# A change to a kernel

A Trainium2 kernel in Tile for eight cores. Each change is traced through the code before it is run; then its result is given, and at the end why.

## The inputs

From the reference program:

~~~python
D_MODEL = 1024
BATCH = 1
SEQ = 512
DEPTH = 2
D_MIX = D_MODEL
RET_HEADS = 8
RET_DK = 64
RET_DV = 64
RET_CHUNK = 128
ROPE_BASE = 10000.0
NSA_HEADS = 8
NSA_KV_HEADS = 2
NSA_GROUP = NSA_HEADS // NSA_KV_HEADS
NSA_DH = 64
CMP_BLOCK = 32
CMP_STRIDE = 16
CMP_HIDDEN = 4 * NSA_DH
SLC_BLOCK = 64
SLC_TOPN = 16
WINDOW = 512
Q_BLOCK = 128
D_FF = 2816
CONV_WIDTH = 3
RMS_EPS = 1e-6
SEL_FORCE = 1e3
NEG_INF = -1e30
IN_SPLITS = (RET_HEADS * RET_DK, RET_HEADS * RET_DK, RET_HEADS * RET_DV, RET_HEADS * RET_DV, NSA_HEADS * NSA_DH, 6 * NSA_KV_HEADS * NSA_DH, 3 * NSA_HEADS)
IN_COLS = 2 * RET_HEADS * RET_DK + 2 * RET_HEADS * RET_DV + NSA_HEADS * NSA_DH + 6 * NSA_KV_HEADS * NSA_DH + 3 * NSA_HEADS
kernel_name = 'hybrid_retnet_nsa_convffn_sandwich'
_drawn_inputs = setup_float32
def setup_float32(seed: int = 0) -> dict:
    key = jax.random.key(0)
    ks = jax.random.split(key, 24)
    nrm = lambda k, shape, s: jax.random.normal(k, shape, jnp.float32) * s
    gain = lambda k: 1.0 + 0.05 * jax.random.normal(k, (DEPTH, D_MODEL), jnp.float32)
    L = CMP_BLOCK * NSA_DH
    return {
        'x': nrm(ks[0], (BATCH, SEQ, D_MODEL), 1.0),
        'ln_mix_pre': gain(ks[1]),
        'ln_mix_post': gain(ks[2]),
        'ln_ffn_pre': gain(ks[3]),
        'ln_ffn_post': gain(ks[4]),
        'w_in': nrm(ks[5], (DEPTH, D_MODEL, IN_COLS), D_MODEL ** -0.5),
        'w_out': nrm(ks[6], (DEPTH, D_MIX, D_MODEL), D_MIX ** -0.5),
        'cmp_k_pos': nrm(ks[7], (DEPTH, CMP_BLOCK, NSA_DH), 0.1),
        'cmp_k_w1': nrm(ks[8], (DEPTH, L, CMP_HIDDEN), L ** -0.5),
        'cmp_k_b1': nrm(ks[9], (DEPTH, CMP_HIDDEN), 0.01),
        'cmp_k_w2': nrm(ks[10], (DEPTH, CMP_HIDDEN, NSA_DH), CMP_HIDDEN ** -0.5),
        'cmp_k_b2': nrm(ks[11], (DEPTH, NSA_DH), 0.01),
        'cmp_v_pos': nrm(ks[12], (DEPTH, CMP_BLOCK, NSA_DH), 0.1),
        'cmp_v_w1': nrm(ks[13], (DEPTH, L, CMP_HIDDEN), L ** -0.5),
        'cmp_v_b1': nrm(ks[14], (DEPTH, CMP_HIDDEN), 0.01),
        'cmp_v_w2': nrm(ks[15], (DEPTH, CMP_HIDDEN, NSA_DH), CMP_HIDDEN ** -0.5),
        'cmp_v_b2': nrm(ks[16], (DEPTH, NSA_DH), 0.01),
        'ffn_w_up': nrm(ks[17], (DEPTH, D_MODEL, 2 * D_FF), D_MODEL ** -0.5),
        'ffn_conv_w': nrm(ks[18], (DEPTH, CONV_WIDTH, 2 * D_FF), CONV_WIDTH ** -0.5),
        'ffn_conv_b': nrm(ks[19], (DEPTH, 2 * D_FF), 0.01),
        'ffn_w_down': nrm(ks[20], (DEPTH, D_FF, D_MODEL), D_FF ** -0.5),
    }
def setup_float32(seed=0):
    import zlib
    import numpy as np
    out = dict(_drawn_inputs(seed))
    spreads = {}
    factors = {'cmp_k_pos': 6.716,
     'cmp_k_b1': 64.0,
     'cmp_k_b2': 64.0,
     'cmp_v_b1': 8.0,
     'cmp_v_b2': 4.471,
     'ffn_conv_b': 4.197}
    for name, (base, spread) in spreads.items():
        noise = np.random.default_rng([zlib.crc32(name.encode()), seed]).standard_normal(out[name].shape)
        drawn = base * np.exp(spread * noise) if base else spread * noise
        out[name] = jnp.asarray(drawn.astype(out[name].dtype))
    for name, factor in factors.items():
        out[name] = (out[name] * factor).astype(out[name].dtype)
    return out
def setup_inputs():
    return {k: jnp.asarray(v).astype(jnp.bfloat16) for k, v in setup_float32(0).items()}
~~~

## The kernel

This version passes the check below. Parts that the changes do not touch are left out, as marked.

~~~python
import ml_dtypes
import numpy as np
import concourse.bass as bass
from concourse import mybir
BF = mybir.dt.bfloat16
F32 = mybir.dt.float32
ACT = mybir.ActivationFunctionType
ALU = mybir.AluOpType
AX = mybir.AxisListType
D = 1024
T = 512
EPS = 1e-6
NEG = -1e30
LNEXP = "natural_log_exp_and_others"
GELU = "gelu_apprx_tanh_and_others"
# ... lines 16 to 35 stand in the diff
    return {"x": (None, ("core_a", "core_b", "hbm"), None)}
def host_tables():
    half = 32
    inv = 1.0 / (10000.0 ** np.linspace(0.0, 1.0, half))
    ang = inv[:, None] * np.arange(T)[None, :]
    c64 = np.concatenate([np.cos(ang), np.cos(ang)], 0)
    s64 = np.concatenate([-np.sin(ang), np.sin(ang)], 0)
    lg = np.log(1.0 - 2.0 ** (-5.0 - np.arange(8)))[:, None, None]
    up, down = np.exp(lg * np.arange(T)), 0.125 * np.exp(-lg * np.arange(T))
    rope = np.stack([np.concatenate([a * up, a * down], 1) for a in (c64[None], s64[None])], 2)
    ident = np.eye(128)
    perm = np.zeros((128, 128))
    for m in range(128):
        base, d = (m // 64) * 64, m % 64
        perm[base + (d + 32) % 64, m] = 1.0
    p = np.arange(128)
    cmask = np.where(p[None, :] > p[:, None], NEG, 0.0)
    c = np.arange(31)
    t = np.arange(4)[None, :, None] * 128 + p[:, None, None]
    kmask = np.where(c[None, None, :] * 16 + 31 <= t, 0.0, NEG).reshape(128, 124)
    kmask_t = np.zeros((128, T))
    kmask_t[0:31] = np.where(c[:, None] * 16 + 31 <= np.arange(T)[None, :], 0.0, NEG)
    ones = np.ones((128, 128))
    first = np.concatenate([ident, ones], 1)
    fold = np.tile(np.eye(64), (2, 2))
    tri = np.where(p[None, :] >= p[:, None], 1.0, 0.0)
    small = np.concatenate([perm, cmask, cmask.T, kmask_t, kmask, fold, tri], 1)
    bf = ml_dtypes.bfloat16
    return first.astype(bf), rope.reshape(8 * 128, 2 * T).astype(bf), small.astype(bf)
def kernel(tc, ins, outs):
    nc = tc.nc
    G = [list(range(8))]
    first_h, rope_h, small_h = host_tables()
    first_d = nc.inline_tensor(first_h, name="first_tab")
    rope_d = nc.inline_tensor(rope_h, name="rope_tab")
    small_d = nc.inline_tensor(small_h, name="small_tab")
    SYNC = mybir.DependencyInfo(mybir.DependencyClass.Sync, mybir.DependencyReason.DATA)
    with (
        tc.sbuf_pool(name="cst", bufs=1) as cst,
# ... lines 75 to 77 left out
        tc.psum_pool(name="ps", bufs=6) as ps,
        tc.psum_pool(name="pa", bufs=1) as pacc,
    ):
        gate = [None]
        def ld(out, in_, eng=None):
            i = (eng or nc.sync).dma_start(out=out, in_=in_)
            if gate[0] is not None:
                tc.add_manual_dep(i.ins, gate[0].ins.name, SYNC, reason="load gate")
            return i
        def big(name="big"):
            return ps.tile([128, T], F32, tag="big", name=name)
        def mm(out, lhsT, rhs, start, stop, **kw):
            return nc.tensor.matmul(out, lhsT=lhsT, rhs=rhs, start=start, stop=stop, **kw)
        xt = act.tile([64, D], BF, name="xt")
        ld(out=xt[:], in_=ins["x"][0, :, :])
        first = cst.tile([128, 256], BF, name="first")
        nc.scalar.dma_start(out=first[:], in_=first_d[:, :])
        ident, ones = first[:, 0:128], first[:, 128:256]
        stag0 = cst.tile([16, 128], BF, name="stag0")
        ld(out=stag0[:], in_=ins["ln_mix_pre"][:, :].rearrange("l (f p) -> (l f) p", p=128))
        pid = nc.sync.partition_id()
        h64 = pid * 64
        g64 = (pid // 4) * 64
        staga = cst.tile([64, 128], BF, name="staga")
        stagp = cst.tile([64, 128], BF, name="stagp")
        stagc = cst.tile([8, 2, 352], BF, name="stagc")
        b2row = cst.tile([1, 2, 64], BF, name="b2row")
# ... lines 105 to 117 stand in the diff
                ld(out=stagc[0:6, av, :], in_=ins["ffn_conv_w"][:, :, bass.ds(c0, 352)].rearrange("l j c -> (l j) c"))
                ld(out=stagc[6:8, av, :], in_=ins["ffn_conv_b"][:, bass.ds(c0, 352)])
        def load_win(l, part):
            if part == 0:
                win[l] = wts.tile([128, 8, 708], BF, name=f"win{l}")
            w = win[l]
            src = ins["w_in"][l].rearrange("(k p) n -> p k n", p=128)
            def sec(dst, col, n=64):
                ld(out=w[:, :, dst : dst + n], in_=src[:, :, bass.ds(col, n)])
# ... lines 127 to 141 left out
        def load_w1(l, part):
            if part == 0:
                w1s[l] = wts.tile([128, 32, 256], BF, tag="w1", name="w1"), wts.tile([128, 2, 2, 64], BF, tag=f"w2{l}", name=f"w2{l}")
            w1, w2 = w1s[l]
            for q in (2 * part, 2 * part + 1):
                for a, nm in enumerate(["k", "v"]):
                    src = ins[f"cmp_{nm}_w1"][l].rearrange("(s d) h -> d s h", d=64)
                    ld(out=w1[64 * a : 64 * a + 64, 8 * q : 8 * q + 8, :], in_=src[:, 8 * q : 8 * q + 8, :])
            if part:
                for a, nm in enumerate(["k", "v"]):
                    ld(out=w2[:, a, :, :], in_=ins[f"cmp_{nm}_w2"][l].rearrange("(c p) d -> p c d", p=128))
        def load_wo(l):
            w = wts.tile([128, 8, D], BF, tag="wo", name=f"wo{l}")
            for q in range(4):
                for a in range(2):
                    src = ins["w_out"][l, 512 * a : 512 * a + 512, :].rearrange("(r p) n -> p r n", p=64)
                    ld(out=w[64 * a : 64 * a + 64, 2 * q : 2 * q + 2, :], in_=src[:, 2 * q : 2 * q + 2, :])
            return w
        def load_wu(l):
            w = wts.tile([128, 8, 704], BF, tag="wu", name="wu")
            src = ins["ffn_w_up"][l].rearrange("(k p) n -> p k n", p=128)
            for kh in range(2):
                for av in range(2):
                    ld(out=w[:, 4 * kh : 4 * kh + 4, 352 * av : 352 * av + 352], in_=src[:, 4 * kh : 4 * kh + 4, bass.ds(pid * 352 + 2816 * av, 352)])
            return w
        def load_wd(l):
            w = wts.tile([128, 3, D], BF, tag="wd", name="wd")
            src = ins["ffn_w_down"][l]
            for i in range(3):
                ld(out=w[0 : MI[i], i, :], in_=src[bass.ds(pid * 352 + 128 * i, MI[i]), :])
# ... lines 172 to 174 left out
        eps = cst.tile([128, 1], F32, name="eps")
        nc.vector.memset(eps[:], EPS)
        one = cst.tile([128, 1], F32, name="one")
        nc.vector.memset(one[:], 1.0)
        def table(set_name, after=None):
            if after is None:
                return nc.scalar.preload_act_table_set(set_name)
            with tc.issue_after(after.ins):
# ... lines 183 to 185 left out
        xps = ps.tile([128, 8, 64], BF, tag="big", name="xps")
        for f in range(8):
            nc.tensor.transpose(xps[:, f, :], xt[:, 128 * f : 128 * f + 128], ident[0:64, 0:64])
        nc.vector.tensor_copy(x[:], xps[:])
        p0 = ps.tile([128, 16], BF, tag="big", name="pr0_ps")
        nc.tensor.transpose(p0[:], stag0[:, :], ident[0:16, 0:16])
        pr0 = cst.tile([128, 16], F32, name="pr0")
        nc.vector.tensor_copy(pr0[:], p0[:])
        pr = cst.tile([128, 128], F32, name="pr")
        prc = cst.tile([128, 48], F32, name="prc")
        def gain(l, j, a):
            src, c = (pr0, 8 * l + 4 * a) if j == 0 else (pr, 16 * j + 8 * l + 4 * a)
# ... lines 198 to 209 left out
        def square_x():
            sqs = []
            for a in range(2):
                sq = rot.tile([128, 4, 64], BF, tag=f"sq{a}", bufs=1, name="sq")
                nc.scalar.activation(sq[:], x[:, 4 * a : 4 * a + 4, :], ACT.Square)
                sqs.append(sq)
            return sqs
        def square_sum(sqs):
            ss = ps.tile([128, 64], F32, tag="big", name="ss")
            for f in range(8):
                last = mm(ss[:], ones, sqs[f // 4][:, f % 4, :], f == 0, f == 7)
            return ss, last
        def square_copy(ss):
            sxx = rot.tile([128, 3, 64], F32, tag="sxx", bufs=1, name="sxx")
            nc.vector.tensor_copy(sxx[:, 2, :], ss[:])
            return sxx
        def sum_squares():
            ss, last = square_sum(square_x())
            return ss, square_copy(ss), last
        def scaled_x(l, j):
            xg = rot.tile([128, 8, 64], F32, tag="xg", bufs=1, name="xg")
            for a in range(2):
                nc.gpsimd.tensor_tensor(xg[:, 4 * a : 4 * a + 4, :], x[:, 4 * a : 4 * a + 4, :], gain(l, j, a), op=ALU.mult)
            return xg
        def warm(after, n=15, rhs=None):
# ... lines 235 to 240 left out
        def gather(pre, rs):
            hT = [rot.tile([128, 4, 64], BF, tag=f"hT{a}", name=f"hT{a}") for a in range(2)]
            ev = [rot.tile([128, 8, 2, 64], BF, tag=f"ev{a}", name=f"ev{a}") for a in range(4)]
            with tc.collective(replica_groups=G, shared_outs=[e[:] for e in ev], sems=4) as cc:
                for a in range(2):
                    hi = nc.vector.tensor_tensor(hT[a][:], pre[:, 4 * a : 4 * a + 4, :], bc4(rs), op=ALU.mult)
# ... lines 247 to 254 left out
                for q in range(4):
                    cc.wait_inc(cc.sems[q], 16, acquire=[ev[q][:]])
            return ev, hi
        def mid_norm(l, j, ln, jn, parts, xg, sxx, split):
            mg = rot.tile([128, 8, 64], BF, tag="mg", bufs=1, name="mg")
            mgg = rot.tile([128, 8, 64], BF, tag="mgg", bufs=1, name="mgg")
            sm = ps.tile([128, 64], F32, tag="big", name="sm")
            sx = ps.tile([128, 2, 64], F32, tag="big", name="sx")
# ... lines 263 to 278 left out
            def weigh(a):
                f0, nf = split[a]
                nc.vector.scalar_tensor_tensor(p1[a][:, 0:nf, 0, :], mg[:, fsl(a), :], 2.0, x[:, fsl(a), :], op0=ALU.mult, op1=ALU.mult)
                nc.gpsimd.tensor_tensor(mgg[:, fsl(a), :], mg[:, fsl(a), :], gain_of(ln, jn, *split[a]), op=ALU.mult)
# ... lines 283 to 289 left out
            with tc.manual_schedule(engines={nc.vector.engine, nc.scalar.engine, nc.gpsimd.engine}):
# ... lines 291 to 311 left out
                nc.vector.tensor_tensor(p1[2][:, 0 : split[2][1], 1, :], mg[:, fsl(2), :], mg[:, fsl(2), :], op=ALU.mult)
                last = sums(2)
                lnv = root(rs1[:, 0, :], sm[:])
                with tc.issue_after(tab.ins):
                    nc.scalar.activation(rs1[:, 1, :], lnv[:], ACT.Exp, scale=-1.0)
                warm(last)
                def hp_mul(eng, f0, nf):
                    fs = slice(f0, f0 + nf)
                    eng.tensor_tensor(hp[:, fs, :], mgg[:, fs, :], rs1[:, 0, :].unsqueeze(1).to_broadcast([128, nf, 64]), op=ALU.mult)
                def hp_add(eng, f0, nf):
                    fs = slice(f0, f0 + nf)
                    eng.tensor_tensor(hp[:, fs, :], hp[:, fs, :], xg[:, fs, :], op=ALU.add)
                hp_mul(nc.gpsimd, 4, 4)
                hp_add(nc.gpsimd, 4, 4)
                nc.vector.tensor_tensor(sxx[:, 0:2, :], sx[:], rs1[:], op=ALU.mult)
                hp_mul(nc.vector, 0, 2)
                nc.vector.tensor_reduce(t[:], sxx[:].rearrange("p a t -> p t a"), axis=AX.X, op=ALU.add)
# ... lines 329 to 332 left out
                ev, hi = gather(hp, rs2)
                for a in range(2):
                    fs = slice(4 * a, 4 * a + 4)
                    nc.vector.tensor_tensor(mg[:, fs, :], mg[:, fs, :], rs1[:, 0, :].unsqueeze(1).to_broadcast([128, 4, 64]), op=ALU.mult)
                    nc.vector.tensor_tensor(x[:, fs, :], x[:, fs, :], mg[:, fs, :], op=ALU.add)
            return ev, hi
        PARTS = ((0, 4), (4, 3), (7, 1))
        DPARTS = ((0, 4), (4, 2), (6, 2))
        def acc_parts(nm, split):
            pools = ((pacc, "pa0"), (pacc, "pa1"), (ps, "big"))
            return [pool.tile([128, nf, 64], F32, tag=tg, name=f"{nm}{a}") for a, ((f0, nf), (pool, tg)) in enumerate(zip(split, pools))]
        xg = scaled_x(0, 0)
        ss, sxx, last = sum_squares()
        warm(last, 12, first[:, 0:256])
        rs = rot.tile([128, 64], BF, tag="rs", name="rs")
        root(rs[:], ss[:])
        ev, hi = gather(xg, rs)
        for l in range(2):
            gate[0] = hi
            if l == 0:
                load_win(0, 1)
                load_small()
                small = cst.tile([128, 4 * 128 + T + 252], BF, name="small")
                ld(out=small[:], in_=small_d[:, :])
                fold, tri = small[:, 508 + T : 636 + T], small[:, 636 + T : 764 + T]
                perm, cmask, cmask_t = small[:, 0:128], small[:, 128:256], small[:, 256:384]
                kmask_t, kmask = small[0:31, 384 : 384 + T], small[:, 384 + T : 508 + T]
                load_win(0, 2)
                rope = cst.tile([128, 2, T], BF, name="rope")
                ld(out=rope[:], in_=rope_d[bass.ds(pid * 128, 128), :].rearrange("p (a t) -> p a t", a=2))
                load_w1(0, 0)
                load_w1(0, 1)
                wo[l] = load_wo(l)
                load_conv()
            W = win[l]
            W1, W2 = w1s[l]
            g1 = None
            def hk(k):
                return ev[k // 2][:, :, k % 2, :]
            t3, t2, t4 = big("t3"), big("t2"), big("t4")
# ... lines 373 to 390 stand in the diff
                gate[0] = g1
                wo[l] = load_wo(l)
                wu[l] = load_wu(l)
                wd[l] = load_wd(l)
            nq = act.tile([128, T], BF, tag="nq", name="nq")
            ksw = act.tile([128, T], BF, tag="ksw", name="ksw")
            blk = act.tile([128, 32, 31], BF, tag="blk", name="blk")
            V = {}
# ... lines 399 to 409 left out
            sdo = act.tile([128, T], BF, tag="sdo", name="sdo")
            sdp = act.tile([128, 256], BF, tag="sdp", name="sdp")
            silu = act.tile([128, 4, 64], BF, tag="silu", name="silu")
            qr = act.tile([64, T], BF, tag="qr", name="qr")
            kr = act.tile([64, T], BF, tag="kr", name="kr")
            qk = act.tile([128, T], BF, tag="qk", name="qk")
            pct = act.tile([32, T], BF, tag="pct", name="pct")
# ... lines 417 to 420 left out
            y = act.tile([128, T], BF, tag="y", name="y")
            ub = act.tile([128, 258], F32, tag="ub", name="ub")
            nms, sds, pTs, obs = {}, {}, {}, {}
# ... lines 424 to 427 left out
            def x_xg():
                V["xg"] = scaled_x(l, 2)
            def x_sq():
                V["sq"] = square_x()
            def x_mm():
# ... lines 433 to 439 stand in the diff
                        blk[:, 16 * s1 : 16 * s1 + 16, :],
                        t3[:].rearrange("p (c s) -> p s c", s=16)[:, :, s1 : s1 + 31],
                        pr[:, c0 : c0 + 16].unsqueeze(2).to_broadcast([128, 16, 31]),
                        op=ALU.add,
                    )
            def tm_mm(m):
                tm = V["tm", m] = big("tm")
                for k in range(8):
                    for j in range(2):
                        mm(tm[64 * j : 64 * j + 64, 0:259], ev[k // 2][:, 2 * m + j, k % 2, :], W[:, k, 448:707], k == 0, k == 7)
            def tm_evac(m):
                tm = V["tm", m]
                nc.scalar.copy(vsw[:, m, :, 0:64], tm[:, 0:128].rearrange("p (b d) -> p b d", b=2))
                nc.scalar.copy(vt[:, m, 0:131], tm[:, 128:259])
            def rm_mm(m):
                n = 128 * (m + 1)
                qsl = slice(128 * m, 128 * m + 128)
                sp = V["sp", m] = [big("s0"), big("s1")]
# ... lines 458 to 465 stand in the diff
                    nm = nms[m, b] = rot.tile([128, 1], BF, tag=f"nm{b}", bufs=4, name="nm")
                    nc.vector.tensor_reduce(nm[:], V["sp", m][b][:, 0:n], axis=AX.X, op=ALU.max, negate=True)
            def rope_mm():
                V["sw"] = big("sw")
                mm(V["sw"][:], perm, qk[:], True, True)
            def rope_qc():
                V["qc"] = act.tile([128, T], BF, tag="qc", name="qc")
                nc.gpsimd.tensor_tensor(V["qc"][:], qk[:], rope[:, 0, :], op=ALU.mult)
            def rope_qs():
                V["qs"] = act.tile([128, T], BF, tag="qs", name="qs")
                nc.vector.tensor_tensor(V["qs"][:], V["sw"][:], rope[:, 1, :], op=ALU.mult)
            def rope_q():
                nc.vector.tensor_tensor(qr[:], V["qc"][0:64, :], V["qs"][0:64, :], op=ALU.add)
            def rope_k():
                nc.vector.tensor_tensor(kr[:], V["qc"][64:128, :], V["qs"][64:128, :], op=ALU.add)
            def cmp_mm():
                ck, cv = V["ck"], V["cv"] = big("ck"), big("cv")
# ... lines 483 to 486 left out
            def gelu_in():
                for a, src in enumerate([V["ck"], V["cv"]]):
                    c0 = 4 * a + 2 * l
                    nc.vector.tensor_tensor(
                        hf[:, a, :, :], src[:, 0:64].rearrange("p (h c) -> p h c", c=32)[:, :, 0:31],
                        pr[:, c0 : c0 + 2].unsqueeze(2).to_broadcast([128, 2, 31]), op=ALU.add,
                    )
                nc.vector.tensor_tensor(hu[:], hf[:], hf[:], op=ALU.mult)
                nc.vector.tensor_scalar(hu[:], hu[:], 0.044715, 1.0, op0=ALU.mult, op1=ALU.add)
                nc.vector.tensor_tensor(hu[:], hu[:], hf[:], op=ALU.mult)
            def gelu_sig():
                nc.scalar.activation(hu[:], hu[:], ACT.Exp, scale=-2.0 * float(np.sqrt(2.0 / np.pi)))
                nc.scalar.activation(hu[:], hu[:], ACT.Ln, bias=one[:])
                nc.scalar.activation(hu[:], hu[:], ACT.Exp, scale=-1.0)
            def gelu_out():
                nc.vector.tensor_tensor(hkv[:], hu[:], hf[:], op=ALU.mult)
            def kv_mm():
                kcp, vcp = V["kcp"], V["vcp"] = big("kcp"), big("vcp")
                for hc in range(2):
                    mm(kcp[0:64, 0:31], W2[:, 0, hc, :], hkv[:, 0, hc, 0:31], hc == 0, hc == 1)
                mm(vcp[0:31, 0:64], ones[0:1, 0:31], b2row[0:1, l, :], True, False)
                for hc in range(2):
                    mm(vcp[0:31, 0:64], hkv[:, 1, hc, 0:31], W2[:, 1, hc, :], False, hc == 1)
            def kv_evac():
                nc.vector.tensor_scalar(kcT[:, 0:31], V["kcp"][0:64, 0:31], pr[0:64, 8 + l : 9 + l], None, op0=ALU.add)
                nc.vector.tensor_copy(vc[0:31, 0:64], V["vcp"][0:31, 0:64])
            def sc_mm():
                scp = V["scp"] = big("scp")
                mm(scp[:, 0:124], ident, kmask, True, False)
                for m in range(4):
                    mm(scp[:, 31 * m : 31 * m + 31], nq[0:64, 128 * m : 128 * m + 128], kcT[:, 0:31], False, m == 3)
            def sct_mm():
                sct = V["sct"] = big("sct")
                mm(sct[0:31, :], kcT[:, 0:31], nq[0:64, :], True, False)
                mm(sct[0:31, :], ident[0:31, 0:31], kmask_t, False, False)
            def sc_max():
                mx = rot.tile([128, 4], F32, tag="mx", name="mx")
                nc.vector.tensor_reduce(mx[:], V["scp"][:, 0:124].rearrange("p (m c) -> p m c", c=31), axis=AX.X, op=ALU.max)
                nc.vector.tensor_scalar(nmc[:], mx[:], -5e29, -1.0, op0=ALU.max, op1=ALU.mult)
            def sc_sub():
                for m in range(4):
                    mm(V["sct"][0:31, 128 * m : 128 * m + 128], nmc[:, m : m + 1].to_broadcast([128, 31]), ident, False, m == 3)
            def sc_exp():
                nc.scalar.activation(pct[0:31, :], V["sct"][0:31, :], ACT.Exp)
            def oc_mm():
                oc = V["oc"] = big("oc")[:, 0:260].rearrange("p (m d) -> p m d", d=65)
                for m in range(4):
                    mm(oc[:, m, :], pct[0:31, 128 * m : 128 * m + 128], vc[0:31, :], True, True)
            def oc_div():
                rc = rot.tile([128, 4], F32, tag="rcc", name="rcc")
                nc.vector.scalar_tensor_tensor(rc[:], V["oc"][:, :, 64], 1e-30, eg1[:, :, 0], op0=ALU.max, op1=ALU.mult)
                nc.vector.reciprocal(rc[:], rc[:])
                nc.vector.tensor_tensor(obc[:], V["oc"][:, :, 0:64], rc[:].unsqueeze(2).to_broadcast([128, 4, 64]), op=ALU.mult)
            def gate_eg():
                nc.scalar.activation(eg[:], vt[:, :, 64:131], ACT.Exp, scale=-1.0)
            def gate_e1():
                nc.gpsimd.tensor_scalar(eg1[:], eg[:, :, 64:67], 1.0, None, op0=ALU.add)
            def gate_sg():
                nc.scalar.activation(sg[:], eg[:, :, 0:64], ACT.Ln, bias=one[:])
                nc.scalar.activation(sg[:], sg[:], ACT.Exp, scale=-1.0)
            def gate_silu():
                nc.gpsimd.tensor_tensor(silu[:], sg[:], vt[:, :, 64:128], op=ALU.mult)
            def rd_mm():
                st = V["rd"] = big("rd")
                for kb in range(4):
                    c = slice(128 * kb, 128 * kb + 128)
                    mm(st[:, c], kr[:, c], qr[:, c], True, True)
            def ro1_mm():
                st = V["ro1"] = big("ro1")
                mm(st[:, 0:384], kr[:, 0:128], qr[:, 128:T], True, True)
                mm(st[:, 384:T], kr[:, 256:384], qr[:, 384:T], True, True)
            def ro2_mm():
                st = V["ro2"] = big("ro2")
                mm(st[:, 0:256], kr[:, 128:256], qr[:, 256:T], True, True)
            def rd_mul():
                nc.vector.tensor_tensor(
                    sdd[:], V["rd"][:].rearrange("p (k q) -> p k q", q=128), tri.unsqueeze(1).to_broadcast([128, 4, 128]), op=ALU.mult
                )
            def ro1_cp():
                nc.scalar.copy(sdo[:], V["ro1"][:])
            def ro2_cp():
# ... lines 568 to 573 left out
            def ro_mm():
# ... lines 575 to 578 left out
            def ro_sq():
                nc.scalar.activation(rsq[:], V["ro"][:], ACT.Square)
            def ro_gate():
                nc.vector.tensor_tensor(og[:], V["ro"][:], silu[:], op=ALU.mult)
            def ro_red():
                V["rss"] = rot.tile([128, 4], F32, tag="rss", name="rss")
                nc.vector.tensor_reduce(V["rss"][:], rsq[:], axis=AX.X, op=ALU.add)
            def ro_rs():
# ... lines 587 to 589 left out
            def ro_norm():
                nc.gpsimd.tensor_tensor(og[:], og[:], V["rss"][:].unsqueeze(2).to_broadcast([128, 4, 64]), op=ALU.mult)
            def pr_mm(m):
                n = 128 * (m + 1)
                qsl = slice(128 * m, 128 * m + 128)
                st = V["st", m] = [big("st0"), big("st1")]
                for kb in range(m + 1):
# ... lines 597 to 610 stand in the diff
                for b in range(2):
                    nc.scalar.activation(pTs[m][b][:, 0:n], V["st", m][b][:, 0:n], ACT.Exp)
            def v_mm(m):
                oa = V["oa", m] = pacc.tile([128, 2, 65], F32, tag=f"pa{m % 2}", name="oa")
                for b in range(2):
                    for kb in range(m + 1):
                        mm(oa[:, b, :], pTs[m][b][:, 128 * kb : 128 * kb + 128], vsw[:, kb, b, :], kb == 0, kb == m)
            def v_div(m):
                oa = V["oa", m]
                rc = rot.tile([128, 2], F32, tag="rc", name="rc")
                nc.vector.scalar_tensor_tensor(rc[:], oa[:, :, 64], 1e-30, eg1[:, m, 1:3], op0=ALU.max, op1=ALU.mult)
                nc.vector.reciprocal(rc[:], rc[:])
                ob = obs[m] = rot.tile([128, 2, 64], BF, tag="ob", bufs=4, name="ob")
                nc.vector.tensor_tensor(ob[:], oa[:, :, 0:64], rc[:].unsqueeze(2).to_broadcast([128, 2, 64]), op=ALU.mult)
            def y_mm(half):
                ms = (2 * half, 2 * half + 1)
                yp = big("yp")
                for k, m in enumerate(ms):
                    c = slice(128 * k, 128 * k + 128)
                    mm(yp[0:64, c], og[:, m, :], ident, True, True)
                    mm(yp[64:128, c], obc[:, m, :], ident, True, False)
                    for b in range(2):
                        last = mm(yp[64:128, c], obs[m][:, b, :], ident, False, b == 1)
                V["y", half], V["last"] = yp, last
            def t1_mm():
                fm(t1, 320, range(8))
            def qk_cp():
                nc.scalar.copy(qk[:], t1[:])
            def y_cp(half):
                if half:
                    nc.scalar.copy(y[:, 256:512], V["y", 1][:, 0:256])
                else:
# ... lines 643 to 655 stand in the diff
                    gate_eg, gate_e1, gate_sg, gate_silu, rd_mm, ro1_mm, ro2_mm, rd_mul, ro1_cp, ro2_cp, ro_mm, ro_sq, ro_gate,
                    ro_red, ro_rs, ro_norm, pr_mm, pr_exp, v_mm, v_div, y_mm, y_cp, t1_mm, qk_cp,
                )}
                for name in ORDER[l].split():
# ... lines 660 to 666 stand in the diff
            with tc.collective(replica_groups=G, shared_outs=[yall[:]], sems=1) as cc:
                cc.remote_dma_broadcast_einops(
                    yall[:], y[:].rearrange("p (s t) -> p s t", s=8), remote_sem=cc.sems[0], rearrange="R p S t -> S p R t"
                )
                cc.wait_inc(cc.sems[0], 16, acquire=[yall[:]])
            mix = acc_parts("mix", PARTS)
            for a, (f0, nf) in enumerate(PARTS):
                for f in range(nf):
                    for r in range(8):
                        g0 = mm(mix[a][:, f, :], wo[l][:, r, 128 * (f0 + f) : 128 * (f0 + f) + 128], yall[:, r, :], r == 0, r == 7)
                        if a == 0 and f == 0 and r == 0:
                            gate[0] = g0
            if l == 0:
                wu[0] = load_wu(0)
            ev, hi = mid_norm(l, 1, l, 2, mix, xg, sxx, PARTS)
            U = wu[l]
            if l == 1:
                gb = cst.tile([128, 2, 256], BF, name="gb")
                for h in range(2):
                    nc.scalar.dma_start(
                        out=gb[64 * h : 64 * h + 64, :, :].rearrange("p a c -> p (a c)"),
                        in_=ins["ln_ffn_post"][1:2, 512 * h : 512 * h + 512].to_broadcast([64, 512]),
                    )
            gt = [rot.tile([MI[i], T], BF, tag=f"g{i}", bufs=1, name="g") for i in range(3)]
            ga = [rot.tile([128, T], BF, tag=f"ga{i % 2}", bufs=1, name="ga") for i in range(3)]
# ... lines 692 to 695 left out
            def cw(st, j):
                c = 8 * st + 3 * l + j
                return prc[:, c : c + 1]
            def cb_(st):
                return prc[:, 8 * st + 6 + l : 8 * st + 7 + l]
            def up(p, col, ks):
                for k in ks:
                    g0 = mm(p[:], U[:, k, col : col + 128], ev[k // 2][:, :, k % 2, :], k == 0, k == 7)
                return g0
            def up_half(p, ks):
                for k in ks:
                    for h, col in enumerate([608, 256]):
                        mm(p[64 * h : 64 * h + 64, :], U[:, k, col : col + 64], ev[k // 2][:, :, k % 2, :], k == 0, k == 7)
            def up_small(p, ks):
                for k in ks:
                    for h, col in enumerate([672, 320]):
                        for b in range(2):
                            r = 64 * h + 32 * b
                            mm(p[r : r + 32, 0:256], U[:, k, col : col + 32], ev[k // 2][:, 4 * b : 4 * b + 4, k % 2, :], k == 0, k == 7, tile_position=(0, r))
            def conv_act(p, st):
                ca = rot.tile([128, T], F32, tag=f"ca{st % 2}", name="ca")
                nc.scalar.activation(ca[:], p[:], ACT.Identity, bias=cb_(st), scale=cw(st, 2))
                return ca
            def conv_dve(p, st, ca):
                cb = rot.tile([128, T], BF, tag=f"cb{st % 2}", name="cb")
                nc.vector.scalar_tensor_tensor(ca[:, 1:T], p[:, 0 : T - 1], cw(st, 1), ca[:, 1:T], op0=ALU.mult, op1=ALU.add)
                nc.vector.scalar_tensor_tensor(cb[:, 2:T], p[:, 0 : T - 2], cw(st, 0), ca[:, 2:T], op0=ALU.mult, op1=ALU.add)
# ... lines 723 to 726 left out
            def prologue():
                if l == 0:
                    pt = big("prc_ps")
                    for st, (h, av, c, n) in enumerate(((0, 0, 0, 128), (0, 1, 0, 128), (0, 0, 128, 128), (0, 1, 128, 128), (0, 1, 256, 64), (0, 1, 320, 32))):
                        mm(pt[0:n, 8 * st : 8 * st + 8], stagc[:, av, c : c + n], ident[0:8, 0:8], True, True)
                    mm(pt[64:128, 32:40], stagc[:, 0, 256:320], ident[0:8, 0:8], True, True)
                    for r, av in ((32, 1), (64, 0), (96, 0)):
                        mm(pt[r : r + 32, 40:48], stagc[:, av, 320:352], ident[0:8, 0:8], True, True, tile_position=(0, r))
# ... lines 735 to 741 stand in the diff
                return None, None
            def x_tok():
                xps = big("xtok_ps")
                for f in range(4):
                    for a, part in enumerate([xh, xl]):
                        for h in range(2):
                            mm(xps[64 * h : 64 * h + 64, 128 * f : 128 * f + 128], part[:, 4 * h + f, :], ident, f == 0 and a == 0, f == 3 and a == 1)
                nc.scalar.copy(xtok[:].rearrange("p a c -> p (a c)"), xps[:])
# ... lines 750 to 760 left out
            def down(f, i):
                if i == 0:
                    dps[f] = pacc.tile([128, T], F32, tag=f"pa{f}", name="dp") if f < 2 else big("dp")
                    if f == 7:
                        dps[8] = big("dq")
                mi = MI[i]
                q, u = f // 2, f % 2
                for half in range(2):
                    dt = dps[7 + half] if f == 7 else dps[f]
                    st, sp = i == 0 and (half == 0 or f == 7), i == 2 and (half == 1 or f == 7)
                    if l == 0:
                        if f < 7 and half:
                            continue
                        c = slice(256 * half, 256 * half + 256) if f == 7 else slice(0, T)
                        mm(dt[:, c], wd[l][0:mi, i, 128 * f : 128 * f + 128], gs[i][:, c], i == 0, i == 2)
                        continue
                    for s4 in (2 * half, 2 * half + 1):
                        c = 64 * (4 * u + s4)
                        for h in range(2):
                            mm(
# ... lines 781 to 783 left out
                                st and s4 % 2 == 0, sp and s4 % 2 == 1,
                            )
            def send(f, cc):
# ... lines 787 to 793 left out
                if f == 7:
                    h = 4 if l == 0 else 256
                    sl = (lambda t, c: t[:, c, :]) if l == 0 else (lambda t, c: t[:, c])
                    nc.vector.tensor_copy(sl(dst, slice(0, h)), sl(src, slice(0, h)))
                    nc.scalar.copy(sl(dst, slice(h, 2 * h)), sl(src2, slice(h, 2 * h)))
# ... lines 799 to 812 left out
            ):
                prologue()
                a0, a1, sm_ = big("a0"), big("a1"), big("sm")
                for ks in ([0, 1], [2, 3], [4, 5, 6, 7]):
                    g0 = up(a0, 0, ks)
                    if l == 0 and ks[0] == 0:
                        gate[0] = g0
                        wd[0] = load_wd(0)
                        load_win(1, 0)
                        load_win(1, 1)
                        load_win(1, 2)
                        load_w1(1, 0)
                    up(a1, 352, ks)
                    if ks[0] != 2:
                        up_small(sm_, ks if ks[0] == 0 else range(2, 8))
# ... lines 828 to 834 stand in the diff
                cv0 = conv_dve(a0, 0, ca0)
                cv1 = conv_dve(a1, 1, ca1)
                nc.scalar.copy(ub[:, 2:258], sm_[:, 0:256])
                for h in range(2):
                    nc.scalar.copy(ub[64 * h + 32 : 64 * h + 64, 0:2], sm_[64 * h : 64 * h + 32, 254:256])
                nc.scalar.activation(cas[:], sm_[:, 0:256], ACT.Identity, bias=cb_(5), scale=cw(5, 2))
                nc.scalar.activation(ub1[:], ub[:, 1:257], ACT.Copy, scale=cw(5, 1))
                nc.scalar.activation(ub0[:], ub[:, 0:256], ACT.Copy, scale=cw(5, 0))
                b0, b1 = big("b0"), big("b1")
                up(b0, 128, range(8))
                gelu(ga[0][:], cv0[:])
                nc.gpsimd.tensor_tensor(cas[:], cas[:], ub1[:], op=ALU.add)
# ... lines 847 to 854 stand in the diff
                up_half(c0, range(8))
                gelu(gas[:], cbs[64:128, :])
                ca1 = conv_act(b1, 3)
                for b in range(2):
                    r = slice(32 * b, 32 * b + 32)
                    nc.gpsimd.tensor_tensor(gt[2][64:96, 256 * b : 256 * b + 256], gas[r, :], cbs[r, :], op=ALU.mult)
                gelu(ga[1][:], cv0[:])
                cv1 = conv_dve(b1, 3, ca1)
                nc.vector.tensor_tensor(gt[1][:], ga[1][:], cv1[:], op=ALU.mult)
# ... lines 864 to 867 left out
                nc.vector.tensor_tensor(gt[2][0:64, :], ga[2][0:64, :], cv0[0:64, :], op=ALU.mult)
# ... lines 869 to 872 left out
                    down(f, 0)
                    down(f, 1)
                for f in range(8):
                    if f == 7:
                        down(f, 0)
# ... lines 878 to 883 stand in the diff
                dn = acc_parts("dn", DPARTS)
                for q, (f, n) in enumerate(piece):
                    a = 0 if f < 4 else 1 if f < 6 else 2
                    f0, nf = DPARTS[a]
                    for r in range(8):
                        mm(dn[a][:, f - f0 : f - f0 + n, :], ident, drcv[q][:, r, :, :], r == 0 and f == f0, r == 7 and f + n == f0 + nf)
                ev, hi = mid_norm(0, 3, 1, 0, dn, xg, sxx, DPARTS)
        dn = [
            pool.tile([128, 128 * n], F32, tag=tg, name=f"dnt{a}")
            for a, (n, pool, tg) in enumerate([(2, pacc, "pa0"), (1, pacc, "pa1"), (1, ps, "big")])
        ]
        cols = [slice(0, 256), slice(256, 384), slice(384, 512)]
# ... lines 896 to 903 left out
        with tc.manual_schedule(engines={nc.tensor.engine, nc.vector.engine, nc.scalar.engine}):
            ss = ps.tile([128, 1], F32, tag="big", name="ssf")
            scratch = big("scratch")
            for a in range(3):
                for q in ([0, 1], [2], [3])[a]:
                    for r in range(8):
                        c = 128 * (q % 2) if a == 0 else 0
                        mm(dn[a][:, c : c + 128], ident, drcv[q][:, r, :, :].rearrange("p f t -> p (f t)"), r == 0 and c == 0, r == 7 and q != 0)
                if a == 1:
                    for _ in range(3):
                        mm(scratch[:], ident, small[:, 0:T], True, True)
                nc.scalar.activation(junk[:, cols[a]], dn[a][:], ACT.Square, accum_out=ssp[:, a : a + 1])
                nc.vector.tensor_tensor(md[:, cols[a]], dn[a][:], gbf[:, cols[a]], op=ALU.mult)
            for a in range(3):
                mm(ss[:], foldf[:], ssp[:, a : a + 1], a == 0, a == 2)
            with tc.issue_after(tab.ins):
                nc.scalar.activation(rs[:], ss[:], ACT.Ln, bias=eps[:], scale=1.0 / D)
                nc.scalar.activation(rs[:], rs[:], ACT.Exp, scale=-0.5)
            with tc.collective(replica_groups=G, shared_outs=[o[:] for o in oall], sems=4) as cc:
                for b in range(4):
                    c = slice(128 * b, 128 * b + 128)
                    nc.vector.scalar_tensor_tensor(oo[b][:], md[:, c], rs[:], xtf[:, c], op0=ALU.mult, op1=ALU.add)
# ... lines 926 to 935 left out
~~~

## The check

Each version is built for the chip and then run in the instruction-level simulator with its race detector on. The run must end, and the outputs must be finite and agree with the reference within bounds. A version can fail by a data race, a semaphore race, a deadlock, NaN or inf, wrong values, a read of memory that it has not written, or a refusal by the build. The simulator fills memory that was never written with NaN and refuses most reads of bytes that still belong to an earlier tile. Tile gives a tile its slot at its first write; tiles of one tag take their slots in the order in which the code first writes them, while other ready work may be reordered; a deadlock over slots is found when the kernel is built.

## Change 1, to the kernel above

~~~diff
--- before.py
+++ after.py
@@ -16,20 +16,20 @@
 MI = [128, 128, 96]
 ORDER = [
     """
-    x_xg rm_mm:3 x_sq blk_add t1_mm rm_red:3 cmp_mm qk_cp rope_qc tm_mm:1 gelu_in rope_mm tm_evac:1
-    tm_mm:0 rope_qs gelu_sig rope_k tm_mm:2 rope_q tm_evac:0 gelu_out rd_mm tm_evac:2 kv_mm rd_mul ro2_mm
-    tm_mm:3 ro2_cp kv_evac rm_mm:1 tm_evac:3 rm_mm:2 rm_red:1 ro1_mm gate_eg sc_mm rm_red:2 gate_sg
-    gate_e1 pr_mm:3 ro1_cp sc_max gate_silu sct_mm pr_exp:3 rm_mm:0 ro_mm rm_red:0 sc_sub ro_sq ro_gate
-    pr_mm:2 sc_exp ro_red oc_mm pr_exp:2 v_mm:3 oc_div pr_mm:1 v_mm:2 v_div:3 pr_exp:1 ro_rs v_div:2
-    v_mm:1 pr_mm:0 v_div:1 x_mm ro_norm pr_exp:0 x_cp v_mm:0 y_mm:1 v_div:0 y_cp:1 y_mm:0 y_cp:0
+    t1_mm blk_add tm_mm:3 qk_cp rope_qc rope_mm tm_evac:3 tm_mm:2 rope_qs x_xg rope_q tm_mm:0 rope_k
+    tm_evac:2 ro1_mm tm_evac:0 ro2_mm rm_mm:2 ro1_cp tm_mm:1 rm_red:2 ro2_cp rm_mm:1 tm_evac:1 rm_mm:3
+    rm_red:1 rd_mm gate_eg rm_red:3 gate_sg gate_e1 cmp_mm gate_silu rd_mul ro_mm gelu_in rm_mm:0 pr_mm:3
+    ro_gate gelu_sig pr_mm:1 rm_red:0 pr_exp:3 gelu_out kv_mm pr_exp:1 v_mm:3 kv_evac pr_mm:0 ro_sq
+    v_div:3 sc_mm pr_exp:0 sct_mm sc_max ro_red v_mm:0 v_mm:1 sc_sub v_div:0 ro_rs pr_mm:2 v_div:1 sc_exp
+    ro_norm pr_exp:2 oc_mm oc_div v_mm:2 v_div:2 y_mm:0 y_mm:1 y_cp:0 y_cp:1
     """,
     """
-    x_xg rm_mm:3 x_sq blk_add t1_mm rm_red:3 cmp_mm qk_cp rope_qc tm_mm:1 gelu_in rope_mm tm_evac:1
-    tm_mm:0 rope_qs gelu_sig rope_k tm_mm:2 rope_q tm_evac:0 gelu_out rd_mm tm_evac:2 kv_mm rd_mul ro2_mm
-    tm_mm:3 ro2_cp kv_evac rm_mm:1 tm_evac:3 rm_mm:2 rm_red:1 ro1_mm gate_eg sc_mm rm_red:2 gate_sg
-    gate_e1 pr_mm:3 ro1_cp sc_max gate_silu sct_mm pr_exp:3 rm_mm:0 ro_mm rm_red:0 sc_sub ro_sq ro_gate
-    pr_mm:2 sc_exp ro_red oc_mm pr_exp:2 v_mm:3 oc_div pr_mm:1 v_mm:2 v_div:3 pr_exp:1 ro_rs v_div:2
-    v_mm:1 pr_mm:0 v_div:1 x_mm ro_norm pr_exp:0 x_cp v_mm:0 y_mm:1 v_div:0 y_cp:1 y_mm:0 y_cp:0
+    t1_mm blk_add x_sq tm_mm:1 qk_cp rope_qc rm_mm:1 tm_evac:1 cmp_mm rm_red:1 rope_mm gelu_in rm_mm:3
+    tm_mm:3 rope_qs gelu_sig tm_mm:0 rope_q rm_red:3 tm_evac:3 tm_mm:2 tm_evac:0 gelu_out rope_k kv_mm
+    tm_evac:2 ro2_mm ro1_mm kv_evac ro2_cp rm_mm:2 ro1_cp sc_mm rm_red:2 gate_eg pr_mm:3 gate_sg gate_e1
+    sc_max rd_mm sct_mm pr_exp:3 rd_mul gate_silu sc_sub rm_mm:0 sc_exp pr_mm:2 rm_red:0 oc_mm pr_exp:2
+    ro_mm oc_div pr_mm:0 v_mm:3 ro_sq ro_gate pr_mm:1 pr_exp:0 ro_red v_mm:0 v_div:3 pr_exp:1 ro_rs
+    v_div:0 v_mm:1 v_div:1 ro_norm v_mm:2 v_div:2 x_xg y_mm:0 y_mm:1 y_cp:0 y_cp:1
     """,
 ]
 def input_shard_spec():
@@ -105,13 +105,13 @@
         nc.gpsimd.memset(staga[:], 0.0)
         def load_small():
             for a, nm in enumerate(["cmp_k_pos", "cmp_v_pos"]):
-                ld(stagp[:, 64 * a : 64 * a + 64], ins[nm][:, :, :].rearrange("l s d -> (l s) d"), nc.scalar)
+                ld(stagp[:, 64 * a : 64 * a + 64], ins[nm][:, :, :].rearrange("l s d -> (l s) d"), nc.gpsimd)
             for a, nm in enumerate(["cmp_k_b1", "cmp_v_b1"]):
-                ld(staga[4 * a : 4 * a + 4, :], ins[nm][:, :].rearrange("l (f p) -> (l f) p", p=128), nc.scalar)
-            ld(staga[8:10, 0:64], ins["cmp_k_b2"][:, :], nc.scalar)
-            ld(b2row[0:1, :, :], ins["cmp_v_b2"][:, :].unsqueeze(0), nc.scalar)
+                ld(staga[4 * a : 4 * a + 4, :], ins[nm][:, :].rearrange("l (f p) -> (l f) p", p=128), nc.gpsimd)
+            ld(staga[8:10, 0:64], ins["cmp_k_b2"][:, :], nc.gpsimd)
+            ld(b2row[0:1, :, :], ins["cmp_v_b2"][:, :].unsqueeze(0), nc.gpsimd)
             for j, nm in enumerate(["ln_mix_post", "ln_ffn_pre", "ln_ffn_post"]):
-                ld(staga[16 + 16 * j : 32 + 16 * j, :], ins[nm][:, :].rearrange("l (f p) -> (l f) p", p=128), nc.scalar)
+                ld(staga[16 + 16 * j : 32 + 16 * j, :], ins[nm][:, :].rearrange("l (f p) -> (l f) p", p=128), nc.gpsimd)
         def load_conv():
             for av in range(2):
                 c0 = pid * 352 + av * 2816
@@ -373,18 +373,18 @@
             def fm(ps_t, cols, ks):
                 for k in ks:
                     mm(ps_t[:], W[:, k, cols : cols + 128], hk(k), k == 0, k == 7)
-            def fm_dup(ps_t, cols, ks):
+            def fm_split(ps_t, cols, ks):
                 nonlocal g1
                 for k in ks:
-                    first_mm = g1 is None
-                    g1 = mm(ps_t[0:64, :], W[:, k, cols : cols + 64], hk(k), k == 0, k == 7)
-                    mm(ps_t[64:128, :], W[:, k, cols : cols + 64], hk(k), k == 0, k == 7)
-                    if l == 1 and first_mm:
-                        gate[0] = g1
-                        load_w1(1, 1)
+                    for b in range(2):
+                        first_mm = g1 is None
+                        g1 = mm(ps_t[64 * b : 64 * b + 64, 0:256], W[:, k, cols : cols + 64], ev[k // 2][:, 4 * b : 4 * b + 4, k % 2, :], k == 0, k == 7)
+                        if l == 1 and first_mm:
+                            gate[0] = g1
+                            load_w1(1, 1)
             t1 = big("t1")
             for ks in ([0, 1], [2, 3], [4, 5, 6, 7]):
-                fm_dup(t2, 128, ks)
+                fm_split(t2, 128, ks)
                 fm(t4, 192, ks)
                 fm(t3, 0, ks)
             if l == 1:
@@ -433,7 +433,14 @@
                 V["ss"] = square_sum(V["sq"])[0]
             def x_cp():
                 V["sxx"] = square_copy(V["ss"])
+            def pra():
+                pt = ps.tile([128, 128], BF, tag="big", name="pra_ps")
+                nc.tensor.transpose(pt[:, 0:64], staga[:, :], ident[0:64, 0:64])
+                nc.tensor.transpose(pt[:, 64:128], stagp[:, :], ident[0:64, 0:64])
+                nc.vector.tensor_copy(pr[:], pt[:])
             def blk_add():
+                if l == 0:
+                    pra()
                 for s1 in range(2):
                     c0 = 64 + 32 * l + 16 * s1
                     nc.vector.tensor_tensor(
@@ -458,8 +465,10 @@
                 for b in range(2):
                     rb = slice(64 * b, 64 * b + 64)
                     mm(sp[b][:, 0:n], nq[rb, qsl], ksw[rb, 0:n], True, False)
-                for b in range(2):
-                    mm(sp[b][:, qsl], ident, cmask, False, True)
+                for h in range(2):
+                    for b in range(2):
+                        r = slice(64 * (b ^ h), 64 * (b ^ h) + 64)
+                        mm(sp[b][:, qsl], ident[r, :], cmask[r, :], False, h == 1)
             def rm_red(m):
                 n = 128 * (m + 1)
                 for b in range(2):
@@ -597,14 +606,19 @@
                     for b in range(2):
                         rb = slice(64 * b, 64 * b + 64)
                         mm(st[b][:, 128 * kb : 128 * kb + 128], ksw[rb, 128 * kb : 128 * kb + 128], nq[rb, qsl], kb == 0, False)
-                for b in range(2):
-                    mm(st[b][:, 128 * m : n], ident, cmask_t, False, False)
-                    mm(
-                        st[b][:, 0:n].rearrange("p (k q) -> p k q", q=128),
-                        nms[m, b][:, 0:1].to_broadcast([128, 128]),
-                        ident.unsqueeze(1).to_broadcast([128, m + 1, 128]),
-                        False, True,
-                    )
+                for h in range(2):
+                    for b in range(2):
+                        r = slice(64 * (b ^ h), 64 * (b ^ h) + 64)
+                        mm(st[b][:, 128 * m : n], ident[r, :], cmask_t[r, :], False, False)
+                for h in range(2):
+                    for b in range(2):
+                        r = slice(64 * (b ^ h), 64 * (b ^ h) + 64)
+                        mm(
+                            st[b][:, 0:n].rearrange("p (k q) -> p k q", q=128),
+                            nms[m, b][r, 0:1].to_broadcast([64, 128]),
+                            ident[r, :].unsqueeze(1).to_broadcast([64, m + 1, 128]),
+                            False, h == 1,
+                        )
             def pr_exp(m):
                 n = 128 * (m + 1)
                 pTs[m] = [rot.tile([128, T], BF, tag=f"p{b}", bufs=4, name="p") for b in range(2)]
@@ -643,13 +657,12 @@
                     nc.vector.tensor_copy(y[:, 0:256], V["y", 0][:, 0:256])
             with tc.manual_schedule(engines={nc.tensor.engine, nc.vector.engine, nc.scalar.engine, nc.gpsimd.engine}):
                 early()
-                nc.scalar.mul(nq[:], t2[:], 0.125)
+                for b in range(2):
+                    lo, hi_ = slice(64 * b, 64 * b + 64), slice(64 - 64 * b, 128 - 64 * b)
+                    c = slice(256 * b, 256 * b + 256)
+                    nc.scalar.mul(nq[lo, c], t2[lo, 0:256], 0.125)
+                    nc.vector.tensor_scalar(nq[hi_, c], t2[lo, 0:256], 0.125, None, op0=ALU.mult)
                 nc.scalar.copy(ksw[:], t4[:])
-                if l == 0:
-                    pt = ps.tile([128, 128], BF, tag="big", name="pra_ps")
-                    nc.tensor.transpose(pt[:, 0:64], staga[:, :], ident[0:64, 0:64])
-                    nc.tensor.transpose(pt[:, 64:128], stagp[:, :], ident[0:64, 0:64])
-                    nc.vector.tensor_copy(pr[:], pt[:])
                 table_ = {f.__name__: f for f in (
                     x_xg, x_sq, x_mm, x_cp, blk_add, tm_mm, tm_evac, rm_mm, rm_red, rope_mm, rope_qc, rope_qs, rope_q, rope_k,
                     cmp_mm, gelu_in, gelu_sig, gelu_out, kv_mm, kv_evac, sc_mm, sct_mm, sc_max, sc_sub, sc_exp, oc_mm, oc_div,
@@ -660,7 +673,11 @@
                     fn, _, arg = name.partition(":")
                     table_[fn](*([int(arg)] if arg else []))
                     if name == "y_mm:0":
+                        if l == 1:
+                            x_mm()
                         warm(V["last"], 3)
+                if l == 1:
+                    x_cp()
             xg = V["xg"]
             sxx = V.get("sxx", sxx)
             yall = rot.tile([128, 8, 64], BF, tag="yall", bufs=1, name="yall")
@@ -735,7 +752,7 @@
                     nc.vector.tensor_copy(prc[:], pt[:, 0:48])
             def x_side():
                 if l == 0:
-                    return scaled_x(1, 0), sum_squares()[1]
+                    return scaled_x(1, 0), square_x()
                 nc.gpsimd.tensor_copy(xh[:], x[:])
                 nc.gpsimd.tensor_tensor(xl[:], x[:], xh[:], op=ALU.subtract)
                 nc.gpsimd.tensor_copy(foldf[:], fold)
@@ -828,7 +845,7 @@
                     if ks[0] == 0:
                         xs = x_side()
                         if l == 0:
-                            xg, sxx = xs
+                            xg, sqs = xs
                         early_gelu = rot.tile([128, 1], F32, tag="eg1", name="early_gelu")
                         nc.scalar.activation(early_gelu[:], one[:], ACT.Gelu_apprx_tanh)
                 ca0, ca1 = conv_act(a0, 0), conv_act(a1, 1)
@@ -847,8 +864,6 @@
                 nc.gpsimd.tensor_tensor(cbs[:], cas[:], ub0[:], op=ALU.add)
                 nc.vector.tensor_tensor(gt[0][:], ga[0][:], cv1[:], op=ALU.mult)
                 up(b1, 480, range(8))
-                if l == 1:
-                    x_tok()
                 ca0 = conv_act(b0, 2)
                 cv0 = conv_dve(b0, 2, ca0)
                 c0 = big("c0")
@@ -878,6 +893,10 @@
                         down(f, 1)
                     down(f, 2)
                     send(f, cc)
+                if l == 0:
+                    sxx = square_copy(square_sum(sqs)[0])
+                else:
+                    x_tok()
                 for q in range(np_):
                     cc.wait_inc(cc.sems[q], 16, acquire=[drcv[q][:]])
             if l == 0:
~~~

### Trace

1. The hunks in order.
 - `ORDER`: both lists are permuted. List 0 loses `x_sq x_mm x_cp`, list 1 loses `x_mm x_cp`. This affects PSUM tags `big` and `pa0/pa1`.
 - `load_small`: nine small loads move from `nc.scalar` to `nc.gpsimd`.
 - `fm_split`: `t2` gets 256 columns per 64-partition half instead of a duplicate.
 - `pra`: the `pr` transposes move into `blk_add`.
 - `rm_mm` and `pr_mm`: the mask and max matmuls split into K=64 halves with row tile `b ^ h`.
 - `nq`: filled by four copies on ScalarE and VectorE.
 - `x_mm`/`x_cp`: explicit for l=1.
 - `x_side`: returns squares only. The sum, and `x_tok`, move after the sends.

2. `fm_split`. With b=0, `t2[0:64, 0:256]` takes `ev[..][:, 0:4, k%2, :]`, 4·64 = 256 tokens. With b=1, `t2[64:128, 0:256]` takes tokens 256 to 511. k runs 0, 1 up to 7 over three calls, with start at k=0 and stop at k=7. Does the second start clear the first half's bits? The Trainium skill (PSUM) gives the zero region as bank × written quadrants; the halves are quadrants 0–1 and 2–3, so they are independent. `g1` still gates `load_w1(1, 1)` on the first matmul only.

3. Is all of `nq` written, from written bytes? b=0: lo=0:64, hi_=64:128, c=0:256, so both partition halves of columns 0:256 come from `t2[0:64, 0:256]`. b=1: lo=64:128, hi_=0:64, c=256:512, source `t2[64:128, 0:256]`. The four rectangles tile 128×512, and columns 256:512 of `t2` are never read. The moved-partition VectorE copy starts at 0 or 64 on both sides, with one PSUM input and bf16 output in SBUF, which is legal. ScalarE and VectorE read one bank × quadrant; Tile's bank tracker serializes such pairs between engines.

4. `pr` after the move. Who reads it before `pra`? List 0 starts `t1_mm blk_add`, and `blk_add` calls `pra()` before its adds. `x_xg`, `gelu_in` and `kv_evac` all come later. The earlier `scaled_x(0, 0)` uses `pr0`, because j == 0. `staga` is zeroed by `nc.gpsimd.memset` and then loaded; Tile orders the overlapping writes. A plain copy is legal on the gpsimd queue, and none of these loads uses a `pid` offset. The bytes are in place under the same names.

5. `rm_mm` values. `ident[r, :]` is [64,128] and `cmask[r, :]` is [64,128]. For b=0, h=0 adds rows 0–63 and h=1 adds rows 64–127; b=1 takes them in reverse. Each sum is the full mask, with stop at h=1. In `pr_mm`, `nms[m, b][r, 0:1]` broadcast to [64,128] against `ident[r, :]` gives each query's negated max over the two halves. Start appears only at kb=0, and later column blocks find clear bits. Values agree with the old form.

6. Can two row tiles write one bank at once? Rows and bank in issue order: score0 (0, sp0), score1 (64, sp1), mask h=0 b=0 (0, sp0), b=1 (64, sp1), then h=1 b=0 (64, sp0), b=1 (0, sp1). Adjacent matmuls always use different banks. The fourth and fifth share rows 64–127, so the fifth cannot stream before the fourth has streamed. The third, of equal N=128, started before the fourth, and the skill (TensorE) states monotone start and end. For sp1, the fourth is separated from the sixth by the fifth on its own rows. The max matmuls in `pr_mm` repeat the pattern. The PSUM page warns that different row tiles into one bank are software's burden, and Tile gives only queue order, so this closes by interleaving rather than by a wait; drain overlap leaves some residue.

7. List 0 producers. `rm_red` 2, 1, 3, 0 each precede their `pr_mm`; `rope_k` precedes `ro1_mm` and `rd_mm`. All four `tm_evac` precede `gate_eg`; `ro1_cp`, `ro2_cp` and `rd_mul` precede `ro_mm`. `gate_silu` precedes `ro_gate`, `ro_sq` precedes `ro_red`, and `gelu_out`, `kv_mm`, `kv_evac`, `sc_mm` come in that order. Every `v_div` precedes `y_mm:0`. List 1 holds the same: `rm_red` 1, 3, 2, 0 before their `pr_mm`, `rope_k` before `ro2_mm`, `kv_evac` before `sc_mm`.

8. Slots of `big`, six. Tightest in list 0: at `pr_mm:1`, `rm_mm:0` holds two, `pr_mm:3` two, and two more are wanted: six. Does it lock? `rm_red:0` on VectorE follows `ro_gate`, whose inputs are issued earlier; `pr_exp:3` on ScalarE follows `gelu_sig`. Neither release needs `pr_mm:1`, so the tensor queue at most stalls. `kv_mm` wants two while `pr_mm:1` holds two.

9. The `pa` tags: list 0 runs v_mm 3 (pa1), 0 (pa0), 1 (pa1), 2 (pa0). `v_div:3` precedes `v_mm:1` and `v_div:0` precedes `v_mm:2`. List 1 keeps this too. No cycle appears.

10. `sxx`. In l=0, `V.get("sxx", sxx)` now returns the initial tile. Its plane 2 is Σx², and `x` is unchanged until `mid_norm` ends, so it stays valid with its single slot still held. In l=1, `x_sq` fills `V["sq"]`, `x_mm` runs at `y_mm:0`, and `x_cp` runs after the loop, before `V.get`. `V["last"]` exists by then.

11. FFN. `sqs` is set at ks=[0, 1] for l=0, after `x` was updated by the previous `mid_norm`; `square_sum` after `send(7)` still precedes `mid_norm(0, 3, ...)`. Its `big` slot is freed by already issued sends. `x_tok` in l=1 writes `xtok` before the final stage; `xh`/`xl` come from `x_side`. The reader of `xtok` lies in the final stage, and nothing printed reads it earlier.

12. Forecast: no certain fault is found. The riskiest new access is the split mask matmuls writing one bank from two row tiles, closed by `r = slice(64 * (b ^ h), ...)`, which puts a same-row matmul between the two. Should it fail, a bank conflict is the likeliest form, with a slot lock behind it. A pass is expected.

Verdict before the run: it passes the check (chance of passing: 72 in 100).

### Result

The version failed with a data race.

~~~text
concourse.bass_interp.WorkerRaceCondition: Worker process crashed during simulation: 1 (exit code 1), 2 (exit code 1), 3 (exit code 1), 4 (exit code 1), 5 (exit code 1), 6 (exit code 1), 7 (exit code 1), 8 (exit code 1)
Worker 1 raised bass_rust.PsumBankConflict: PSUM bank conflict (core 0): PE WRITE(s0_413) and the earlier PE WRITE(s0_413) both use PSUM bank 0, partitions 0-31, and nothing orders them: the earlier instruction is PE instruction #252 and engine PE is only synchronized with PE instructions through #176. PSUM collision: two Tensor Engine matmuls from different row tiles (stationary operands at SBUF partitions 0 and 64, tiling mode 64x128) write the same PSUM bank quadrant (partitions 0-127 and 0-127) without ordering. The PE array runs different row tiles of one tiling mode concurrently; on trn2 [cut]
Prior Instruction I-417 :  PE Matmult out=[dt.float32@s0_413_set+256:[[512, 128], [1, 128]]] in=[dt.bfloat16@small_218_set+128:[[1276, 64], [1, 128]], dt.bfloat16@first_114_set:[[256, 64], [1, 128]]] start_tensor_calc=False stop_tensor_calc=False tile_size=(64, 128) tile_position=(0, 0) ldweights=False  layer=timed_kernel
Current Instruction I-419 :  PE Matmult out=[dt.float32@s0_413_set+256:[[512, 128], [1, 128]]] in=[dt.bfloat16@small_218_set+81792:[[1276, 64], [1, 128]], dt.bfloat16@first_114_set+16384:[[256, 64], [1, 128]]] start_tensor_calc=False stop_tensor_calc=True tile_size=(64, 128) tile_position=(64, 0) ldweights=False  update:S[PE_88]+=5 layer=timed_kernel
Prior Instruction Traceback:
File "kernel.py", line 674, in kernel
table_[fn](*([int(arg)] if arg else []))
File "kernel.py", line 471, in rm_mm
mm(sp[b][:, qsl], ident[r, :], cmask[r, :], False, h == 1)
File "kernel.py", line 90, in mm
return nc.tensor.matmul(out, lhsT=lhsT, rhs=rhs, start=star
~~~

## Trying a fix

Step 6 posed the question but closed it wrongly. The split mask line in `rm_mm` sets it off. Offset 256 in both outputs is `qsl` of `rm_mm:2`, first in list 0. I-417 is h=0, b=0 (`small` offset 128, rows 0-63). I-419 is h=1, b=0: 81792 = 64·1276+128 and 16384 = 64·256 put its operands at partition 64. Both write all quadrants of `s0`; the one matmul between them, to `sp[1]`, orders nothing. The message is cut after "on trn2". A repair must keep one bank off two row tiles of one mode. A 64-row half of `ident` reaches only 64 output rows, so the full mask needs K=128, as before. `pr_mm` has the same slip twice, in the `cmask_t` and `nms` matmuls, so those are restored too.

~~~diff
--- before.py
+++ after.py
@@ -466,8 +466,6 @@
                     rb = slice(64 * b, 64 * b + 64)
                     mm(sp[b][:, 0:n], nq[rb, qsl], ksw[rb, 0:n], True, False)
-                for h in range(2):
-                    for b in range(2):
-                        r = slice(64 * (b ^ h), 64 * (b ^ h) + 64)
-                        mm(sp[b][:, qsl], ident[r, :], cmask[r, :], False, h == 1)
+                for b in range(2):
+                    mm(sp[b][:, qsl], ident, cmask, False, True)
             def rm_red(m):
                 n = 128 * (m + 1)
@@ -607,17 +605,12 @@
                         rb = slice(64 * b, 64 * b + 64)
                         mm(st[b][:, 128 * kb : 128 * kb + 128], ksw[rb, 128 * kb : 128 * kb + 128], nq[rb, qsl], kb == 0, False)
-                for h in range(2):
-                    for b in range(2):
-                        r = slice(64 * (b ^ h), 64 * (b ^ h) + 64)
-                        mm(st[b][:, 128 * m : n], ident[r, :], cmask_t[r, :], False, False)
-                for h in range(2):
-                    for b in range(2):
-                        r = slice(64 * (b ^ h), 64 * (b ^ h) + 64)
-                        mm(
-                            st[b][:, 0:n].rearrange("p (k q) -> p k q", q=128),
-                            nms[m, b][r, 0:1].to_broadcast([64, 128]),
-                            ident[r, :].unsqueeze(1).to_broadcast([64, m + 1, 128]),
-                            False, h == 1,
-                        )
+                for b in range(2):
+                    mm(st[b][:, 128 * m : n], ident, cmask_t, False, False)
+                    mm(
+                        st[b][:, 0:n].rearrange("p (k q) -> p k q", q=128),
+                        nms[m, b][:, 0:1].to_broadcast([128, 128]),
+                        ident.unsqueeze(1).to_broadcast([128, m + 1, 128]),
+                        False, True,
+                    )
             def pr_exp(m):
                 n = 128 * (m + 1)
~~~

Each `sp[b]` and `st[b]` now takes 64-row matmuls from row tile 64·b only, then full 128-row ones, the form that passed before the change. The stop flags and sums match, and no tile or slot is added. The rest of the change stays: orders, `fm_split`, the four `nq` copies, `pra`, the gpsimd loads and the moved sums. The failure came in the first `rm_mm`, so a later fault in those parts could still be hidden; their traced order looks sound. Chance of passing: 88 in 100.

The patched version passed the check.

The run confirms the cause: the check passes with K=128 mask and max matmuls (not run on a chip). The patch cures the fault and gives up the K=64 splits in both functions; the `pr_mm` hunk was not tested alone. "must keep one bank off" is too strong, since a wait also serves. "needs K=128" is false: copies of both halves on rows `64 * b` allow K=64.

## Why change 1 failed

The deciding rule stands in the Trainium skill's PSUM page: different row tiles may not write one bank × quadrant at once, and software must synchronise them; queue order alone does not. Before the change each mask and max matmul used all 128 rows, so a bank met only one 64-row tile, at `64 * b`. On a chip that page gives error 1004 or wrong sums for overlapping writes; whether these overlap there is not run.

The trace in hindsight. Step 6 went wrong. It listed the right rows and banks, then wrote that the case "closes by interleaving rather than by a wait", after citing the warning and saying that Tile gives only queue order. It assumed that one matmul on shared rows and monotone start and end keep two writes to a bank apart. Packed row tiles start about 4 ns apart and overlap, and an ordered start and end does not stop two of them from writing one bank at the same time. The printed loop sufficed: for one `b`, `b ^ h` takes both 0 and 1, so the bank receives both row tiles with no wait between.

Step 6 is right that adjacent matmuls "always use different banks", but that orders nothing between two that are not adjacent. It is also right that the max matmuls in `pr_mm` "repeat the pattern", so its closure fails there for the same reason. Step 12 repeats the false closure, although it names the right place and a bank conflict as the likeliest failure.

To carry over. Where matmuls run on row tiles of one tiling mode, list the row tile of every write to each PSUM bank and quadrant. Writes from two different row tiles of one tiling mode to one bank and quadrant need a wait or an explicit drain between them; otherwise each row tile needs a bank or quadrant of its own. Matmuls placed in between are no substitute.
